# A change to a kernel

A Trainium2 kernel in raw Bass. Each change is traced through the code before it is run; then its result is given, and at the end why.

## The inputs

From the reference program:

~~~python
D_MODEL = 1024
BATCH = 1
SEQ = 512
DEPTH = 2
CHUNK = 64
N_META = 16
N_A_LAYERS = DEPTH // 2
N_B_LAYERS = DEPTH - N_A_LAYERS
CONV_W = 3
HEAD_DIM = 64
N_HEADS = D_MODEL // (2 * HEAD_DIM)
ROT_DIM = HEAD_DIM // 4
ROPE_THETA = 500000.0
Q_BLOCK = 128
N_GROUPS = 4
EXPERTS_PER_GROUP = 8
N_EXPERTS = N_GROUPS * EXPERTS_PER_GROUP
TOP_K = 2
D_EXPERT = 512
ROW_BLOCK = 128
EPS = 1e-6
kernel_name = "yoco_shortconv_diffattn_hiermoe"
_drawn_inputs = setup_inputs
def setup_inputs(seed: int = 0) -> dict:
    key = jax.random.key(seed)
    ks = jax.random.split(key, 24)
    d, f, e = D_MODEL, D_EXPERT, N_EXPERTS
    nrm = lambda k, shp, s: jax.random.normal(k, shp, jnp.float32) * s
    gain = lambda k, shp: 1.0 + 0.02 * jax.random.normal(k, shp, jnp.float32)
    return {
        "x": jax.random.normal(ks[0], (BATCH, SEQ, d), jnp.float32),
        "meta_tokens": nrm(ks[1], (N_META, d), 1.0),
        "a_norm": gain(ks[2], (N_A_LAYERS, d)),
        "a_w_in": nrm(ks[3], (N_A_LAYERS, d, 3 * d), d ** -0.5),
        "a_conv": nrm(ks[4], (N_A_LAYERS, CONV_W, d), CONV_W ** -0.5),
        "a_w_out": nrm(ks[5], (N_A_LAYERS, d, d), d ** -0.5),
        "kv_norm": gain(ks[6], (d,)),
        "w_kv": nrm(ks[7], (d, 2 * d), d ** -0.5),
        "b_norm": gain(ks[8], (N_B_LAYERS, d)),
        "b_w_q": nrm(ks[9], (N_B_LAYERS, d, d), d ** -0.5),
        "b_lambda": nrm(ks[10], (N_B_LAYERS, 4, HEAD_DIM), 0.1),
        "b_subln": gain(ks[11], (N_B_LAYERS, 2 * HEAD_DIM)),
        "b_w_out": nrm(ks[12], (N_B_LAYERS, d, d), d ** -0.5),
        "ffn_norm": gain(ks[13], (DEPTH, d)),
        "r_group": nrm(ks[14], (DEPTH, d, N_GROUPS), d ** -0.5),
        "r_group_b": nrm(ks[15], (DEPTH, N_GROUPS), 0.01),
        "r_expert": nrm(ks[16], (DEPTH, d, e), d ** -0.5),
        "r_expert_b": nrm(ks[17], (DEPTH, e), 0.01),
        "e_gate": nrm(ks[18], (DEPTH, e, d, f), d ** -0.5),
        "e_up": nrm(ks[19], (DEPTH, e, d, f), d ** -0.5),
        "e_down": nrm(ks[20], (DEPTH, e, f, d), f ** -0.5),
        "final_norm": gain(ks[21], (d,)),
    }
def setup_inputs(seed=0):
    import zlib
    import numpy as np
    out = dict(_drawn_inputs(seed))
    spreads = {}
    factors = {'b_norm': 3.684,
     'b_subln': 4.117,
     'r_group_b': 8.0,
     'r_expert_b': 3.019,
     'final_norm': 2.749}
    for name, (base, spread) in spreads.items():
        noise = np.random.default_rng([zlib.crc32(name.encode()), seed]).standard_normal(out[name].shape)
        drawn = base * np.exp(spread * noise) if base else spread * noise
        out[name] = __import__('jax').numpy.asarray(drawn.astype(out[name].dtype))
    for name, factor in factors.items():
        out[name] = (out[name] * factor).astype(out[name].dtype)
    return out
~~~

## The kernel

This version passes the check below. Parts that the changes do not touch are left out, as marked.

~~~python
import math
from contextlib import ExitStack
import concourse.bass as bass
from concourse import mybir
F32 = mybir.dt.float32
F32R = mybir.dt.float32r
U32 = mybir.dt.uint32
I32 = mybir.dt.int32
ALU = mybir.AluOpType
ACT = mybir.ActivationFunctionType
AX = mybir.AxisListType.X
P = 128
D = 1024
KC = D // P
SEQ, META = 512, 16
NX = SEQ // P
LEN = SEQ + META
HALF = LEN // 2
W = 512
FE = 512
FC = FE // P
G, EPG = 4, 8
E = G * EPG
HD, NH = 64, 8
ROT = HD // 4
EPS = 1e-6
LAM_INIT = 0.8 - 0.6 * math.exp(-0.3)
C = 64
# ... lines 29 to 31 left out
DH = D // 2
# ... lines 33 to 40 left out
U_KVQ = U_MOE0 + 3 * (E - len(LEAD))
# ... lines 42 to 47 left out
QUARTERS = 4
S_IN, S_AOUT = 0, 3 * KC
S_KVQ = S_AOUT + 2 * QUARTERS
S_BOUT = S_KVQ + 6 * QUARTERS
# ... lines 52 to 55 left out
for _name, _n in (("ident", P), ("upper", P), ("ones", P), ("iota", E), ("iota100", EPG),
                  ("more", (NBLK - 1) * E), ("cos", 5 * ROT), ("sin", 5 * ROT), ("row", 10), ("slot", C), ("half", 1), ("head", 1), ("eps", 1), ("minus_half", NH)):
# ... lines 58 to 60 left out
def rows(t):
    return P if t < NX else META
def cols(t):
    return (META + t * P, META + (t + 1) * P) if t < NX else (0, META)
class Tally:
    def __init__(self, eng, sem):
        self.eng, self.sem, self.n = eng, sem, 0
    def order(self, ins):
        ins.then_inc(self.sem, 1)
        self.n += 1
        self.eng.wait_ge(self.sem, self.n)
def build(nc, x, meta_tokens, a_norm, a_w_in, a_conv, a_w_out, kv_norm, w_kv, b_norm, b_w_q, b_lambda, b_subln,
          b_w_out, ffn_norm, r_group, r_group_b, r_expert, r_expert_b, e_gate, e_up, e_down, final_norm, table, out):
    with ExitStack() as ctx:
        def sb(name, shape, dt=F32):
            return ctx.enter_context(nc.sbuf_tensor(name, shape, dt))
        def sem(name):
            return ctx.enter_context(nc.semaphore(name))
        hn_dram = [nc.dram_tensor(f"hn_rows{l}", [(LEN, SEQ)[l], D], F32).ap() for l in range(2)]
# ... lines 80 to 82 left out
        with ExitStack() as names:
            parts = [names.enter_context(nc.sbuf_tensor(f"parts{i}", [P, n], F32R))
                     for i, n in enumerate([UNIT] * RING + [KC * LEN, KC * LEN, (NX + 1) * D, KC * LEN])]
        ring_parts, (act17_parts, front_parts, middle_parts, third_parts) = parts[:RING], parts[RING:]
        ring = sb("ring", [P, RING, UNIT])
        act17 = sb("act17", [P, KC * LEN])
        arena = sb("arena", [P, 2 * KC * LEN + (NX + 1) * D])
        h = sb("h", [P, NX + 1, D])
        nat = sb("nat", [P, 2, D])
        knat = sb("knat", [P, 2, W])
# ... lines 93 to 99 left out
        lam = sb("lam", [P, 8])
# ... lines 101 to 111 left out
        small = sb("small", [P, 64])
# ... lines 113 to 125 left out
        before = act17[:, 1024:1216].rearrange("p (c n) -> p c n", n=E)
# ... lines 127 to 133 left out
        kT = arena[:, 0:KC * LEN].rearrange("p (k n) -> p k n", k=KC)
        V = arena[:, KC * LEN:KC * LEN + 5 * D].rearrange("p (t n) -> p t n", n=D)
        third = arena[:, KC * LEN + 5 * D:]
        actT2 = third.rearrange("p (k n) -> p k n", k=KC)
        lead_w = arena[:, 0:2 * KC * LEN].rearrange("p (u n) -> p u n", u=2)[:, :, 0:UNIT]
        lead_down = arena[:, KC * LEN + 5 * D:KC * LEN + 5 * D + UNIT]
        tail = arena[:, KC * LEN + UNIT:KC * LEN + 5 * D]
# ... lines 141 to 150 left out
        va = KC * LEN
        c_gate = arena[:, va:va + 2 * LEN].rearrange("p (b n) -> p b n", b=2)
        cu = arena[:, va + 2 * LEN:va + 3 * LEN + 2]
        z = arena[:, va + 3 * LEN + 2:va + 4 * LEN + 2]
        chunks = lambda ap: ap.rearrange("p (k n) -> p k n", k=KC)
        act17_low = chunks(act17_parts[:, :])
        front_high = chunks(front_parts[:, :])
        third_part = chunks(third_parts[:, :])
# ... lines 159 to 167 stand in the diff
            if t == NX and k == 1:
                return square[0:META, :]
            return arena[0:rows(t), (2 * t + k) * D:(2 * t + k + 1) * D]
        def cst(name, r=P):
            a, n = CONST[name]
            return const[0:r, a:a + n]
        ident = cst("ident")
        ps = ctx.enter_context(nc.psum_tensor("ps", [P, 8, W], F32))
        flat = ps[:, :, :].rearrange("p b n -> p (b n)")
# ... lines 177 to 180 left out
        unit_used = sem("unit_used")
# ... lines 182 to 216 left out
        more_hot, more_tabled = [sem(f"more_hot{l}") for l in range(2)], [sem(f"more_tabled{l}") for l in range(2)]
        more_hidden, more_h_turned = [sem(f"more_hidden{l}") for l in range(2)], [sem(f"more_h_turned{l}") for l in range(2)]
        more_hT, more_down = [sem(f"more_hT{l}") for l in range(2)], [sem(f"more_down{l}") for l in range(2)]
        more_y, more_scattered = [sem(f"more_y{l}") for l in range(2)], [sem(f"more_scattered{l}") for l in range(2)]
        y_landed = [[sem(f"y_landed{l}{s}") for s in range(NX + 1 - l)] for l in range(2)]
# ... lines 222 to 228 stand in the diff
        heads_meaned, heads_rooted = sem("heads_meaned"), sem("heads_rooted")
        o_turned, oT_copied = sem("o_turned"), sem("oT_copied")
        final_landed, final_ready = sem("final_landed"), sem("final_ready")
        stored = [sem(f"stored{b}") for b in range(2)]
        block = ctx.enter_context(nc.Block())
# ... lines 234 to 241 left out
        SPLITS = {i: n + 1 for n, i in enumerate(SPLIT_ORDER)}
        B_OUT_AT = {n: S_BOUT + i for i, n in enumerate((1, 3, 5, 7, 9, 11, 13, 15))}
        JOBS = ([("k", f, t) for f in range(2) for t in range(NX + 1)]
                + [("v", f, t) for f in range(2) for t in range(NX + 1)]
                + [("q", f, t) for f in range(2) for t in range(NX)])
        O_BANK = [4] * (NX - 1) + [0]
        SPLIT_AFTER = {5 * u + q: S_KVQ + (u + 1) * QUARTERS + q for u in range(5) for q in range(QUARTERS)}
        ROT_JOBS = [p for p, j in enumerate(JOBS) if j[0] != "v"]
# ... lines 250 to 255 stand in the diff
                return ps[:, 2 * (n % 2):2 * (n % 2) + 2, 0:keys(i)]
            return flat[:, 0:4 * W].rearrange("p (c n) -> p c n", c=2)[:, :, 0:keys(i)]
        MADE = {m + 1 for m in range(U_AOUT, U_MOE0, 2)} | {m + 1 for m in range(U_KVQ, U_QT, 2)} | {m + 1 for m in range(U_BOUT, U_MOE1, 2)} | {U_QT}
        def landing(n):
            return 16 * sum(m not in MADE for m in range(n % RING, n + 1, RING))
# ... lines 261 to 273 left out
        def turned_rows(t):
            return flat[:, t % 2 * KC * P:(t % 2 + 1) * KC * P].rearrange("p (k n) -> p k n", k=KC)
# ... lines 276 to 308 left out
        def _(sp):
            free_at = {}
            def unit(n, src, **k):
                if n >= RING:
                    sp.wait_ge(unit_used, free_at[n % RING])
# ... lines 314 to 323 left out
            sp.dma_start(h[0:META, NX, :], meta_tokens).then_inc(x_landed[NX], 16)
            w_in = a_w_in[0].rearrange("(p k) n -> p k n", k=KC)
            for f in range(2):
                if f == 1:
                    sp.wait_ge(param_landed, 16 * N_PARAM)
                for s, part in enumerate((1, 2, 0)):
                    unit(U_IN + 3 * f + s, w_in[:, :, part * D + f * W:part * D + (f + 1) * W], k=KC)
            w_o = a_w_out[0].rearrange("(k p) n -> p k n", p=P)
            for f in range(2):
                split_unit(U_AOUT + 2 * f, w_o[:, :, f * W:(f + 1) * W])
# ... lines 334 to 336 left out
            def experts(layer):
                done = {"gate": 2, "up": 2, "down": 3}
                def load(ex, u, part, wait):
                    n = U_MOE[layer] + 3 * u + ORDER.index(part)
                    sp.wait_ge(unit_used, free_at[n % RING] if wait is None else wait)
                    expert_load(layer, part, bass.ds(ex, 1), ring[:, n % RING, :], ring_landed[n % RING])
                    free_at[n % RING] = U_MOE[layer] + 3 * (E - len(LEAD) - 2 + u) + done[part]
                def load_lead(ex):
                    i = LEAD.index(ex)
                    if i == 1:
                        for a in range(2):
# ... lines 348 to 351 left out
                            for b, part in enumerate(("gate", "up")):
                                expert_load(layer, part, bass.ds(ex, 1), lead_w[:, b, :], lead_landed, slice(a * UNIT // 2, (a + 1) * UNIT // 2))
                    else:
                        sp.wait_ge(lead_used, lead_done(layer, LEAD[i - 1]) + 1)
                        for b, part in enumerate(("gate", "up")):
# ... lines 357 to 367 left out
                else:
                    sp.wait_ge(av_done, len(STEPS))
                    expert_load(layer, "down", bass.ds(0, 1), lead_down, lead_down_landed)
                expert_load(layer, "up", bass.ds(0, 1), lead_w[:, 1, :], lead_landed)
                sp.wait_ge(unit_used, U_MOE[layer])
# ... lines 373 to 397 left out
            for f in range(4):
# ... lines 399 to 401 left out
                split_unit(U_KVQ + 2 * f, wkv[:, :, f * W:(f + 1) * W])
            wq = b_w_q[0].rearrange("(p k) n -> p k n", k=KC)
            for f in range(2):
                split_unit(U_KVQ + 8 + 2 * f, wq[:, :, f * W:(f + 1) * W])
            free_at[U_QT % RING] = U_QT + 1
            wo = b_w_out[0].rearrange("(k p) n -> p k n", p=P)
            for f in range(2):
                split_unit(U_BOUT + 2 * f, wo[:, :, f * W:(f + 1) * W])
# ... lines 410 to 418 left out
        def _(pool):
            def alone():
                pool.sem_inc(passed, 1)
            for i, g in enumerate((ffn_norm[0], kv_norm, ffn_norm[1], b_norm[0])):
# ... lines 423 to 439 left out
            def root_heads(i):
                pool.wait_ge(heads_meaned, i + 1)
                nc.gpsimd.tensor_tensor(small[:, 32:40], small[:, 24:32], cst("minus_half"), ALU.pow).then_inc(heads_rooted, 1)
                pool.wait_ge(heads_rooted, i + 1)
            def moe(layer):
# ... lines 445 to 451 left out
                def gather(b, column, n):
# ... lines 453 to 455 left out
                    pool.indirect_dma_start(nat[:, b, 0:DH], None, hn_halves[layer], bass.IndirectOffsetOnAxis(src_now[:, b:b + 1], 0),
                                            bounds_check=2 * (LEN, SEQ)[layer] - 1, oob_is_err=False).then_inc(gathered[layer][b], 16)
                def pair(q, first, last):
                    for u in range(2):
                        n = q * 4 + 2 + 2 * u if not last else q * 4 + 2 + u
                        if not last:
# ... lines 462 to 481 left out
                with pool.If(more > 0):
                    pool.wait_ge(more_steps[layer], MORE_STEPS)
                    pool.wait_ge(more_rows[layer], 2)
                    with pool.Fori(0, more) as b:
# ... lines 486 to 490 left out
                        pool.indirect_dma_start(nat[:, 0, 0:DH], None, hn_halves[layer], bass.IndirectOffsetOnAxis(src_now[:, 0:1], 0),
                                                bounds_check=2 * (LEN, SEQ)[layer] - 1, oob_is_err=False).then_inc(more_gathered[layer], 16)
# ... lines 493 to 498 left out
                for t in range(nt):
                    for k in range(2):
                        pool.dma_start(y_in(t, k), y_dram[layer][k * SPREAD + t * P:k * SPREAD + t * P + rows(t), :]
                                       ).then_inc(y_landed[layer][t], 16)
# ... lines 503 to 524 stand in the diff
            step = Tally(act, act_step)
            def root_mean_square(phase, t):
                r = rows(t)
                step.order(nc.scalar.activation(nat[0:r, t % 2, :], h[0:r, t, :], ACT.Square, scale=1.0 / math.sqrt(D),
                                                accum_out=ssq[0:r, t:t + 1]))
# ... lines 530 to 545 left out
            def weight_high(i):
# ... lines 547 to 551 left out
                elif n_high >= RING:
                    act.wait_ge(unit_used, n_high - RING + 1)
                if S_KVQ <= i < S_BOUT:
                    f, q = divmod(i - S_KVQ, QUARTERS)
                    for k in range(2):
                        part = src[:, k * W:(k + 1) * W]
# ... lines 558 to 560 left out
                nc.scalar.copy(high, src).then_inc(w_high_ready, 1)
            def act_high(i):
# ... lines 563 to 572 left out
                nc.scalar.copy(high, src).then_inc(act_high_ready, 1)
# ... lines 574 to 584 left out
            for j in range(KC):
# ... lines 586 to 590 left out
                nc.scalar.copy(c_gate[:, j % 2, :].rearrange("p (a n) -> p a n", a=2), ps[:, g:g + 2, 0:HALF]).then_inc(c_copied, 1)
# ... lines 592 to 599 left out
            def moe(layer):
# ... lines 601 to 605 left out
                for k in range(2):
# ... lines 607 to 609 left out
                    if (layer, k) == (0, 0):
                        act.wait_ge(lam_ready, 1)
                        nc.scalar.activation(lam[:, 2:4], lam[:, 0:2], ACT.Exp).then_inc(lam_exp, 1)
                def pair(q, early):
                    for u in range(2):
# ... lines 615 to 617 left out
                        else:
                            act.wait_ge(unit_used, ring_uses(layer, q, u, early) + 2)
                        nc.scalar.activation(silu[:, u, :], ps[:, 2 + u, 0:FE // 2], ACT.Silu).then_inc(silu_ready, 1)
                        act.wait_ge(hidden_turned, E * layer + q * 2 + u + 1)
                        nc.scalar.copy(hT[:, u, :], ps[:, 4 + u, 0:FE // 2]).then_inc(hT_ready, 1)
                        if lead:
                            act.wait_ge(lead_used, lead_done(layer, 2 * q + u) + 2)
                        else:
                            act.wait_ge(unit_used, ring_uses(layer, q, u, early) + 3)
                        if not first:
                            act.wait_ge(scattered[layer][u], q * 16)
                        nc.scalar.copy(y_out[:, u, :], ps[:, 6 + u, :]).then_inc(y_ready, 1)
# ... lines 630 to 634 left out
                with act.If(more > 0):
                    act.wait_ge(scattered[layer][0], 16 * PAIRS)
                    with act.Fori(0, more) as b:
                        act.wait_ge(more_up[layer], b + 1)
                        nc.scalar.activation(silu[:, 0, :], ps[:, 2, 0:FE // 2], ACT.Silu).then_inc(more_silu[layer], 1)
                        act.wait_ge(more_h_turned[layer], b + 1)
                        nc.scalar.copy(hT[:, 0, :], ps[:, 4, 0:FE // 2]).then_inc(more_hT[layer], 1)
                        act.wait_ge(more_down[layer], b + 2)
                        nc.scalar.copy(y_out[:, 0, :], ps[:, 6, :]).then_inc(more_y[layer], 1)
# ... lines 644 to 650 left out
            for p, (kind, f, t) in enumerate(JOBS):
                r = rows(t)
                act.wait_ge(proj_done, p + 1)
                if kind == "v":
                    if f == 0 and t == NX:
                        act.wait_ge(v_cleared, 1)
                    dst = V[0:r, t, f * W:(f + 1) * W]
                else:
                    n = ROT_JOBS.index(p)
# ... lines 660 to 664 left out
                nc.scalar.activation(dst, ps[0:r, 4 + p % 4, :], ACT.Copy, scale=rstd[0:r, t:t + 1]).then_inc(proj_copied, 1)
                if p in SPLIT_AFTER:
                    weight_high(SPLIT_AFTER[p])
            def copy_aT(n):
                i = STEPS[n][0]
# ... lines 670 to 679 stand in the diff
                    act.wait_ge(o_turned, i - 1)
                nc.scalar.copy(nat[:, i % 2, :], flat[:, 6 * W:8 * W]).then_inc(o_copied, 1)
                act.wait_ge(o_copied, i + 1)
                if i == 0:
                    act.wait_ge(rot_turned, len(ROT_JOBS))
# ... lines 685 to 687 left out
            for n, (i, hh) in enumerate(STEPS):
                if n >= NH and n % NH == 3:
                    copy_o(n // NH - 1)
                if n >= 3:
                    act.wait_ge(a_turned, n - 2)
                s = score_view(n)
# ... lines 694 to 700 stand in the diff
                    weight_high(B_OUT_AT[n])
            for n in range(len(STEPS) - 2, len(STEPS)):
                copy_aT(n)
            act.wait_ge(scores_done, 2 * len(STEPS))
            act_high(T_BOUT)
# ... lines 706 to 713 left out
        def _(pe):
            mm = nc.tensor.matmul
            def turn(phase, t):
# ... lines 717 to 720 left out
                for k in range(KC):
                    last = nc.tensor.transpose(flat[:, k * P:k * P + r], nat[0:r, t % 2, turned_from(k):(k // (KC // 2) + 1) * DH:KC // 2], ident[0:r, 0:r])
                last.then_inc(turned[phase], 1)
# ... lines 724 to 727 left out
            for j in range(KC):
                for s in range(3):
                    g = 3 * j + s
                    if g == 2:
                        pe.wait_ge(param_landed, 16 * N_PARAM)
                        nc.tensor.transpose(ps[:, 7, 0:3 * KC], stage_conv, ident[0:3 * KC, 0:3 * KC]).then_inc(conv_turned, 1)
# ... lines 734 to 741 left out
                    for k in range(KC):
                        for i, (w, acts) in enumerate(((high, front_high), (high, act17_low), (low, front_high))):
                            for a in range(2):
                                last = mm(ps[:, b + a, 0:HALF], w[:, k, :], acts[:, k, a * HALF:(a + 1) * HALF],
                                          start=(k == 0 and i == 0), stop=(k == KC - 1 and i == 2))
                    last.then_inc(in_done, 1)
                    if j % 4 == 3:
                        pe.wait_ge(in_done, g + 1)
                        pe.sem_inc(unit_used, 1)
            def product(bank, high, low, n, first_piece):
                w_low, w_high = (chunks(ring_parts[m % RING][:, :]) for m in (n, n + 1))
                for k in range(KC):
                    if first_piece is not None and k % 2 == 0:
                        pe.wait_ge(w_low_ready, SPLITS[first_piece + k // 2])
                    for i, (x, w) in enumerate(((high, w_high), (high, w_low), (low, w_high))):
                        last = mm(bank, x[:, k, :], w[:, k, :], start=(k == 0 and i == 0), stop=(k == KC - 1 and i == 2))
                return last
            def out_proj(layer, t):
# ... lines 760 to 766 left out
                for f in range(2):
                    last = product(ps[0:r, b + f, :], high, low, n + 2 * f, (S_AOUT, S_BOUT)[layer] + f * QUARTERS if t == 0 else None)
                last.then_inc(out_done, 1)
            def logits(layer, t):
# ... lines 771 to 773 left out
                for k in range(KC):
                    last = mm(ps[0:r, 2, t * (G + E):(t + 1) * (G + E)], actT[:, k, a:a + r], wr[:, layer, k, :],
                              start=(k == 0), stop=(k == KC - 1))
                last.then_inc(logits_done, 1)
            def gate_up(b, pair_w, halfway=None):
                for k in range(KC):
                    a, c = divmod(k, KC // 2)
                    x = xT[:, b, (2 * c + a) * C:(2 * c + a + 1) * C]
                    for f in range(2):
                        w = pair_w[:, :, k * FE:(k + 1) * FE].rearrange("p g (m q i) -> p g q m i", q=2, i=2)[:, :, f]
                        last = mm(ps[f * C:(f + 1) * C, 2 + b, :].rearrange("p (g m i) -> p g m i", g=2, i=2), x, w, start=(k == 0), stop=(k == KC - 1))
                    if halfway is not None and k == KC // 2 - 1:
                        last.then_inc(halfway, 1)
                return last
            def turn_block(b):
                pe.sem_inc(passed, 1)
                for c in range(KC // 2):
                    last = nc.tensor.transpose(ps[:, b, c * P:(c + 1) * P], nat[:, b, c:DH:KC // 2], ident)
                return last
            def turn_hidden(b):
                pe.sem_inc(passed, 1)
                for c in range(2):
                    last = nc.tensor.transpose(ps[:, 4 + b, c * P:(c + 1) * P], hidden[:, b, c:FE // 2:2], ident)
                return last
            def down(b, w):
                for f in range(FC):
                    a, c = divmod(f, 2)
                    for o in range(2):
                        last = mm(ps[o * C:(o + 1) * C, 6 + b, :], hT[:, b, (2 * c + a) * C:(2 * c + a + 1) * C],
                                  w[:, f * D + o * DH:f * D + (o + 1) * DH], start=(f == 0), stop=(f == FC - 1))
                return last
            def table_rows(column, nt):
                for n in range(2 * nt):
                    for f in range(2):
                        last = mm(ps[f * C:(f + 1) * C, 2, column:column + E], at_slot[:, n, :], row_of[:, n, :],
                                  start=(n == 0), stop=(n == 2 * nt - 1))
                return last
            def moe(layer):
                nt = tiles_of(layer)
                ph = 1 + 2 * layer
                for t in range(nt):
                    out_proj(layer, t)
                    if layer == 1 and t == 0:
                        pe.wait_ge(exp_done, 2 * len(STEPS))
# ... lines 818 to 821 left out
                    if t == nt - 1:
                        pe.wait_ge(out_done, (NX + 1) * layer + nt)
                        pe.sem_inc(unit_used, 4)
# ... lines 825 to 836 left out
                mm(ps[:, 3, 0:span], cst("ones"), before[:, 0:nt + 1, :].rearrange("p t e -> p (t e)"), start=False, stop=True
# ... lines 838 to 840 left out
                def pair(q, early, last_pair):
                    for u in range(2):
# ... lines 843 to 848 left out
                        else:
# ... lines 850 to 852 left out
                            gate_up(u, ring[:, gs:us + 1, :]).then_inc(unit_used, 2)
# ... lines 854 to 867 left out
                        else:
                            down(u, ring[:, ds, :]).then_inc(unit_used, 1)
# ... lines 870 to 877 left out
                with pe.If(more > 0):
                    pe.wait_ge(y_ready, E * layer + E)
                    pe.sem_inc(more_down[layer], 1)
# ... lines 881 to 895 left out
            def turn_stream(t):
# ... lines 897 to 900 left out
                for k in range(KC):
                    last = nc.tensor.transpose(turned_rows(t)[:, k, 0:r], h[0:r, t, k:D:KC], ident[0:r, 0:r])
                last.then_inc(turned[2], 1)
            def project(p):
                kind, f, t = JOBS[p]
# ... lines 906 to 912 left out
                last = product(ps[0:r, 4 + p % 4, :], high, low, U_KVQ + 2 * u, S_KVQ + u * QUARTERS if t == 0 else None)
                last.then_inc(proj_done, 1)
                if t == (NX - 1 if kind == "q" else NX):
                    pe.wait_ge(proj_done, p + 1)
                    pe.sem_inc(unit_used, 2)
            def turn_rot(n):
                _, f, t = JOBS[ROT_JOBS[n]]
                r = rows(t)
                pe.wait_ge(roped, n + 1)
                if n >= 2:
                    pe.wait_ge(rot_copied, n - 1)
                for c in range(4):
                    last = nc.tensor.transpose(ps[:, 2 + n % 2, c * P:c * P + r], knat[0:r, n % 2, c * P:(c + 1) * P], ident[0:r, 0:r])
                last.then_inc(rot_turned, 1)
# ... lines 927 to 929 left out
            for p in range(len(JOBS)):
# ... lines 931 to 933 left out
                while p >= NX - 1 and nrot < len(ROT_JOBS) and ROT_JOBS[nrot] <= p - 1:
                    turn_rot(nrot)
                    nrot += 1
            while nrot < len(ROT_JOBS):
                turn_rot(nrot)
                nrot += 1
# ... lines 940 to 971 stand in the diff
            def turn_o(i):
                pe.wait_ge(o_ready, i + 1)
                b = O_BANK[i]
                for k in range(KC):
                    last = nc.tensor.transpose(flat[:, b * W + k * P:b * W + (k + 1) * P], nat[:, i % 2, k * P:(k + 1) * P], ident)
                last.then_inc(o_turned, 1)
            pe.wait_ge(rot_copied, len(ROT_JOBS))
            pe.wait_ge(proj_copied, len(JOBS))
            last_n = len(STEPS) - 1
            for n in range(len(STEPS) + 3):
                if n <= last_n:
                    scores(n)
# ... lines 984 to 990 stand in the diff
                    turn_a(n - 2)
                if n >= 3:
                    weigh(n - 3)
            moe(1)
        @block.vector
        def _(dve):
            v = nc.vector
            step = Tally(dve, dve_step)
            order = step.order
            def rstd_tile(phase, t):
                r = rows(t)
                dve.wait_ge(squared, 5 * phase + t + 1)
                v.reciprocal(rstd[0:r, t:t + 1], ssq[0:r, t:t + 1]).then_inc(rstd_ready, 1)
            def gained(dst, t, g):
                r = rows(t)
                return v.tensor_tensor(dst, flat[:, 0:KC * P].rearrange("p (k n) -> p k n", k=KC)[:, :, 0:r],
                                       bcast(gain[:, g, :], r, 2), ALU.mult)
# ... lines 1008 to 1028 left out
            order(v.tensor_scalar(gain[:, 4, :], gain[:, 4, :], HD ** -0.5, None, ALU.mult))
            lp = stage_lam.rearrange("p (a b d) -> p a b d", a=2, b=2)
            order(v.tensor_tensor(lp[:, :, 0, :], lp[:, :, 0, :], lp[:, :, 1, :], ALU.mult))
            v.tensor_reduce(lam[:, 0:2], lp[:, :, 0, :], AX, ALU.add).then_inc(lam_ready, 1)
            order(v.tensor_scalar(subln[:, :], subln[:, :], 1.0 - LAM_INIT, None, ALU.mult))
            order(v.memset(cu[:, 0:2], 0.0))
            halves = lambda ap: ap.rearrange("p (a n) -> p a n", a=2)
            for j in range(KC):
# ... lines 1037 to 1039 left out
                if j == 0:
                    dve.wait_ge(conv_turned, 1)
                    v.tensor_copy(conv[:, :], ps[:, 7, 0:3 * KC]).then_inc(conv_ready, 1)
# ... lines 1043 to 1045 left out
                v.tensor_tensor(halves(cu[:, 2:]), halves(c_gate[:, j % 2, :]), ps[:, b:b + 2, 0:HALF], ALU.mult).then_inc(u_taken, 1)
# ... lines 1047 to 1049 left out
                order(v.tensor_scalar(z, cu[:, 0:LEN], conv[:, j:j + 1], None, ALU.mult))
                for k in (1, 2):
                    order(v.scalar_tensor_tensor(z, cu[:, k:k + LEN], conv[:, k * KC + j:k * KC + j + 1], z, ALU.mult, ALU.add))
# ... lines 1053 to 1058 left out
                v.tensor_tensor(halves(actT2[:, j, :]), halves(z), ps[:, b:b + 2, 0:HALF], ALU.mult).then_inc(b_taken, 1)
# ... lines 1060 to 1063 left out
            def first_max(vals, n, width, top, index, onehot):
# ... lines 1065 to 1068 left out
                order(v.scalar_tensor_tensor(tmp, tmp, -100.0, bcast(cst("iota100")[:, 0:width], n, 1), ALU.mult, ALU.add))
                order(v.tensor_reduce(index, tmp, AX, ALU.min))
                order(v.tensor_tensor(onehot, iota, bcast(index, width, 2), ALU.is_equal))
            def moe(layer):
                nt = tiles_of(layer)
                ph = 1 + 2 * layer
                def add_tile(t):
                    r, b = rows(t), 4 + 2 * (t % 2)
                    dve.wait_ge(out_done, (NX + 1) * layer + t + 1)
                    v.tensor_tensor(h[0:r, t, :], h[0:r, t, :], flat[0:r, b * W:(b + 2) * W], ALU.add).then_inc(mixed, 1)
# ... lines 1079 to 1090 left out
                lg = ps[:, 2, 0:nt * (G + E)].rearrange("p (t n) -> p t n", t=nt)
                if nt > NX:
                    order(v.memset(logit[:, NX, :], 0.0))
                    v.tensor_tensor(logit[0:META, NX, :], lg[0:META, NX, :], rbias[0:META, layer, :], ALU.add).then_inc(dve_step, 1)
                    step.n += 1
                order(v.tensor_tensor(logit[:, 0:NX, :], lg[:, 0:NX, :], bcast(rbias[:, layer, :], NX, 1), ALU.add))
# ... lines 1097 to 1126 left out
                dve.sem_inc(members, 1)
# ... lines 1128 to 1151 left out
                def row_numbers(table, t3, dst, src, note):
                    add, row, fold = (t3[:, c, :] for c in range(3))
# ... lines 1154 to 1166 left out
                def pair(q, last):
                    for u in range(2):
                        dve.wait_ge(silu_ready, E * layer + q * 2 + u + 1)
                        v.tensor_tensor(hidden[:, u, :], silu[:, u, :], ps[:, 2 + u, FE // 2:], ALU.mult).then_inc(hidden_ready, 1)
                        if not (last and u == 1):
# ... lines 1172 to 1180 left out
                with dve.If(more > 0):
# ... lines 1182 to 1192 left out
                    mo(v.tensor_tensor_scan(run, spread, spread, 0.0, ALU.add, ALU.bypass))
                    for b in range(MAXMORE):
                        mo(v.tensor_scalar(spread, run, float(b), None, ALU.is_le))
                        mo(v.tensor_reduce(small[0:1, 16 + b:17 + b], spread, AX, ALU.add))
                    mo(v.tensor_copy(more_i[:, 0, :], small[0:1, 16:16 + MAXMORE]))
                    mo(v.tensor_scalar(more_i[:, 1, :], more_i[:, 0, :], E - 1, None, ALU.bitwise_and))
                    assert n0 == MORE_STEPS
                    for b in range(1, NBLK):
                        if b > 1:
                            dve.wait_ge(more_tabled[layer], b - 1)
                        mo(v.tensor_scalar(rank_b[:, 0:2 * nt], ranks, -float(b * C), None, ALU.add))
# ... lines 1204 to 1206 left out
                    for ins in row_numbers(ps[:, 2, 0:(NBLK - 1) * E], tab_more, dst_more, src_more, mo):
                        ins.then_inc(more_rows[layer], 1)
                    with dve.Fori(0, more) as b:
# ... lines 1210 to 1212 left out
                        v.tensor_tensor(hidden[:, 0, :], silu[:, 0, :], ps[:, 2, FE // 2:], ALU.mult).then_inc(more_hidden[layer], 1)
                dve.nop()
            def combine(layer, t):
                r = rows(t)
                dve.wait_ge(y_landed[layer][t], 32)
                order(v.scalar_tensor_tensor(h[0:r, t, :], y_in(t, 0), gate[0:r, 0, t:t + 1], h[0:r, t, :], ALU.mult, ALU.add))
                v.scalar_tensor_tensor(h[0:r, t, :], y_in(t, 1), gate[0:r, 1, t:t + 1], h[0:r, t, :], ALU.mult, ALU.add
# ... lines 1220 to 1229 left out
            def rotate(n):
                p = ROT_JOBS[n]
                _, f, t = JOBS[p]
# ... lines 1233 to 1236 left out
                X = knat[0:r, n % 2, :].rearrange("p (g d) -> p g d", d=HD)[:, :, 0:ROT]
# ... lines 1238 to 1242 left out
                order(v.tensor_tensor(A, X, cc, ALU.mult))
                order(v.tensor_tensor(B[:, :, 0:hr], X[:, :, hr:], ss[:, :, 0:hr], ALU.mult))
                order(v.tensor_tensor(B[:, :, hr:], X[:, :, 0:hr], ss[:, :, hr:], ALU.mult))
                v.tensor_tensor(X, A, B, ALU.add).then_inc(roped, 1)
            def take_rot(n):
                kind, f, t = JOBS[ROT_JOBS[n]]
                r = rows(t)
                dve.wait_ge(rot_turned, n + 1)
                dst, a = (kT, cols(t)[0]) if kind == "k" else (qT, t * P)
                src = ps[:, 2 + n % 2, :].rearrange("p (c n) -> p c n", c=4)[:, :, 0:r]
                v.tensor_copy(dst[:, 4 * f:4 * f + 4, a:a + r], src).then_inc(rot_copied, 1)
            for p in range(len(JOBS)):
                if p in ROT_JOBS:
                    n = ROT_JOBS.index(p)
# ... lines 1257 to 1261 left out
            take_rot(len(ROT_JOBS) - 1)
            dve.wait_ge(lam_exp, 1)
            order(v.tensor_tensor(lam[:, 4:5], lam[:, 3:4], lam[:, 2:3], ALU.subtract))
            order(v.tensor_scalar(lam[:, 5:6], lam[:, 4:5], -LAM_INIT, None, ALU.add))
            def maxima(n):
                i = STEPS[n][0]
                s = score_view(n)
                for c0, c1 in ((0, 2),) if i < NX - 1 else ((0, 1), (1, 2)):
                    dve.wait_ge(scores_done, 2 * n + c1)
                    order(v.memset(s[0:HD, c0:c1, keys(i) - HD:keys(i)], -3.4028235e38))
                    o = 4 + 2 * (n % 2)
# ... lines 1273 to 1290 stand in the diff
                v.tensor_tensor(o, o, bcast(small[:, 32:40], P, 2), ALU.mult).then_inc(o_ready, 1)
            def take_o(i):
                dve.wait_ge(o_turned, i + 1)
                v.tensor_scalar(actT[:, :, i * P:(i + 1) * P], flat[:, O_BANK[i] * W:(O_BANK[i] + 2) * W].rearrange("p (k n) -> p k n", k=KC), subln[:, :], None,
                                ALU.mult).then_inc(oT_copied, 1)
            for n in range(len(STEPS)):
# ... lines 1297 to 1299 left out
                if n >= NH and n % NH == 4:
                    mean_heads(n // NH - 1)
                if n >= NH and n % NH == 5:
                    norm_heads(n // NH - 1)
                if n >= NH and n % NH == 7:
                    take_o(n // NH - 1)
                if n - 1 in B_OUT_AT:
                    weight_low(B_OUT_AT[n - 1])
            difference(len(STEPS) - 1)
# ... lines 1309 to 1315 left out
            for t in range(NX):
# ... lines 1317 to 1319 left out
                order(v.reciprocal(rstd[:, t:t + 1], ssq[:, t:t + 1]))
                v.scalar_tensor_tensor(result[:, t, :], h[:, t, :], rstd[:, t:t + 1], final_gain, ALU.mult, ALU.mult).then_inc(final_ready, 1)
_INS = ["x", "meta_tokens", "a_norm", "a_w_in", "a_conv", "a_w_out", "kv_norm", "w_kv", "b_norm", "b_w_q", "b_lambda", "b_subln",
        "b_w_out", "ffn_norm", "r_group", "r_group_b", "r_expert", "r_expert_b", "e_gate", "e_up", "e_down", "final_norm"]
def constants():
# ... lines 1325 to 1329 left out
    put("ident", np.eye(P))
# ... lines 1331 to 1338 left out
    for i in range(NX):
        pos[i] = META + i * P + np.arange(P)
    pos[NX, :META] = np.arange(META)
# ... lines 1342 to 1345 left out
    put("eps", EPS)
    put("minus_half", -0.5)
    row = np.arange(5)[None, :] * P + np.arange(P)[:, None]
    there = row < LEN
# ... lines 1350 to 1352 left out
    put("head", (np.arange(P)[:, None] < META))
# ... lines 1354 to 1371 left out
~~~

## The check

Each version is built for the chip and then run in the instruction-level simulator with its race detector on. The run must end, and the outputs must be finite and agree with the reference within bounds. A version can fail by a data race, a semaphore race, a deadlock, NaN or inf, wrong values, a read of memory that it has not written, or a refusal by the build. The simulator fills memory that was never written with NaN and refuses most reads of bytes that still belong to an earlier tile. The race detector takes semaphore waits and drains, with what follows from them, as order. Queue order serves between TensorE's matmuls and transposes, except in the row-tile case below; on another engine it does not order a compute instruction's write after an earlier compute instruction's read, whatever the distance. It also counts as data races, when nothing orders them, two engines on one PSUM bank and 32-partition quadrant, reads included; two matmuls from different row tiles of one tiling mode into one bank and quadrant; and two Pool instructions in which different Q7 cores both read or both write the same 16 partitions, the cores being counted from each operand's start partition. A wait on an engine's compute instruction covers its earlier compute instructions. Most reads of SBUF or PSUM bytes last written under another tensor's name are refused, padding included.

## Change 1, to the kernel above

~~~diff
--- before.py
+++ after.py
@@ -159,9 +159,7 @@
         w_high = middle_parts[:, 4 * LEN + 2:4 * LEN + 2 + 2 * UNIT // 4].rearrange("p (b k n) -> p b k n", b=2, k=KC)
         qT = chunks(ring[:, U_QT % RING, :])
         prob = third[:, 0:6 * LEN].rearrange("p (b c n) -> p b c n", b=3, c=2)
-        probT = (h[:, NX, 4 * P:8 * P], third[:, 6 * LEN:6 * LEN + 4 * P])
-        metaT = third[:, 6 * LEN + 4 * P:6 * LEN + 6 * P].rearrange("p (b n) -> p b n", b=2)
-        q_pad = h[:, NX, 0:4 * P].rearrange("p (b c n) -> p b c n", b=2, c=2)
+        probT = (h[:, NX, 0:5 * P], third[:, 6 * LEN:6 * LEN + 5 * P])
         final_gain = knat[:, :, :].rearrange("p b n -> p (b n)")
         square = final_gain
         def y_in(t, k):
@@ -222,7 +220,7 @@
         combined = [sem(f"combined{l}") for l in range(2)]
         proj_done, proj_copied = sem("proj_done"), sem("proj_copied")
         roped, rot_turned, rot_copied = sem("roped"), sem("rot_turned"), sem("rot_copied")
-        v_cleared, pads_clear, q_padded = sem("v_cleared"), sem("pads_clear"), sem("q_padded")
+        v_cleared = sem("v_cleared")
         scores_done, max_ready, exp_done = sem("scores_done"), sem("max_ready"), sem("exp_done")
         a_ready, a_turned, aT_copied, av_done = sem("a_ready"), sem("a_turned"), sem("aT_copied"), sem("av_done")
         o_copied, o_squared, o_ready = sem("o_copied"), sem("o_squared"), sem("o_ready")
@@ -250,6 +248,7 @@
         STEPS = [(i, hh) for i in range(NX) for hh in range(NH)]
         def keys(i):
             return META + P * (i + 1)
+        prob_sum = small[:, 40:64].rearrange("p (b n) -> p b n", n=8)[:, 0:3:2, :]
         def score_view(n):
             i = STEPS[n][0]
             if i < NX - 1:
@@ -503,22 +502,8 @@
             moe(0)
             pool.wait_ge(combined[0], NX + 1)
             nc.gpsimd.memset(V[:, NX, :], 0.0).then_inc(v_cleared, 1)
-            pool.wait_ge(proj_done, len(JOBS))
-            nc.gpsimd.memset(metaT, 0.0).then_inc(pads_clear, 1)
-            nc.gpsimd.memset(q_pad, 0.0).then_inc(pads_clear, 1)
-            pool.wait_ge(pads_clear, 2)
-            pool.wait_ge(rot_copied, len(ROT_JOBS))
-            for n, (i, hh) in enumerate(STEPS):
-                if n >= 2:
-                    pool.wait_ge(scores_done, 2 * (n - 1))
-                for c in range(2):
-                    nc.gpsimd.tensor_copy(q_pad[c * HD:(c + 1) * HD, n % 2, c, :], qT[c * HD:(c + 1) * HD, hh, i * P:(i + 1) * P]
-                                          ).then_inc(q_padded, 1)
-                if n >= NH and n % NH == 5:
-                    pool.wait_ge(q_padded, 2 * n + 2)
-                    root_heads(n // NH - 1)
-            pool.wait_ge(q_padded, 2 * len(STEPS))
-            root_heads(NX - 1)
+            for i in range(NX):
+                root_heads(i)
             moe(1)
         @block.scalar
         def _(act):
@@ -670,10 +655,7 @@
                 act.wait_ge(a_turned, n + 1)
                 if n >= 2:
                     act.wait_ge(av_done, n - 1)
-                else:
-                    act.wait_ge(pads_clear, 2)
-                nc.scalar.copy(probT[n % 2][:, 0:(i + 1) * P], flat[:, 4 * W:4 * W + (i + 1) * P]).then_inc(aT_copied, 1)
-                nc.scalar.copy(metaT[0:META, n % 2, :], flat[0:META, 5 * W:5 * W + P]).then_inc(aT_copied, 1)
+                nc.scalar.copy(probT[n % 2][:, 0:(i + 2) * P], flat[:, 4 * W:4 * W + (i + 2) * P]).then_inc(aT_copied, 1)
             def copy_o(i):
                 act.wait_ge(av_done, NH * (i + 1))
                 if i >= 2:
@@ -694,7 +676,7 @@
                 for c in range(2):
                     act.wait_ge(max_ready, 2 * n + c + 1)
                     nc.scalar.activation(prob[:, n % 3, c, 0:keys(i)], s[:, c, :], ACT.Exp, bias=small[:, 4 + 2 * (n % 2) + c:5 + 2 * (n % 2) + c],
-                                         accum_out=small[:, 48 + 2 * (n % 3) + c:49 + 2 * (n % 3) + c]).then_inc(exp_done, 1)
+                                         accum_out=(prob_sum[:, i % 2, hh:hh + 1], small[:, 48 + n % 3:49 + n % 3])[c]).then_inc(exp_done, 1)
                 if n >= 2:
                     copy_aT(n - 2)
                 if n in B_OUT_AT:
@@ -940,32 +922,31 @@
             def scores(n):
                 i, hh = STEPS[n]
                 s = score_view(n)
-                pe.wait_ge(q_padded, 2 * n + 2)
                 for c in range(2):
                     if i == NX - 1:
                         pe.wait_ge(exp_done, 2 * n - 1 + c)
                     elif n >= 2 and c == 0:
                         pe.wait_ge(exp_done, 2 * (n - 1))
-                    q = q_pad[:, n % 2, c, :]
+                    q = qT[c * HD:(c + 1) * HD, hh, i * P:(i + 1) * P]
                     for a in range(0, keys(i), W):
                         b = min(a + W, keys(i))
-                        last = mm(s[:, c, a:b], q, kT[:, hh, a:b], start=True, stop=True)
+                        last = mm(s[:, c, a:b], q, kT[c * HD:(c + 1) * HD, hh, a:b], start=True, stop=True)
                     last.then_inc(scores_done, 1)
             def turn_a(n):
                 i = STEPS[n][0]
                 pe.wait_ge(a_ready, n + 1)
                 if n >= 1:
-                    pe.wait_ge(aT_copied, 2 * n)
+                    pe.wait_ge(aT_copied, n)
                 for j in range(i + 1):
                     nc.tensor.transpose(flat[:, 4 * W + j * P:4 * W + (j + 1) * P], prob[:, n % 3, 0, META + j * P:META + (j + 1) * P], ident)
-                nc.tensor.transpose(ps[:, 5, 0:P], prob[:, n % 3, 0, 0:P], ident).then_inc(a_turned, 1)
+                nc.tensor.transpose(flat[:, 4 * W + (i + 1) * P:4 * W + (i + 2) * P], prob[:, n % 3, 0, 0:P], ident).then_inc(a_turned, 1)
             def weigh(n):
                 i, hh = STEPS[n]
-                pe.wait_ge(aT_copied, 2 * n + 2)
+                pe.wait_ge(aT_copied, n + 1)
                 if hh == 0 and i >= 1:
                     pe.wait_ge(o_copied, i)
                 o = flat[:, 6 * W + hh * P:6 * W + (hh + 1) * P]
-                mm(o, metaT[:, n % 2, :], V[:, NX, hh * P:(hh + 1) * P], start=True, stop=False)
+                mm(o, probT[n % 2][:, (i + 1) * P:(i + 2) * P], V[:, NX, hh * P:(hh + 1) * P], start=True, stop=False)
                 for j in range(i + 1):
                     last = mm(o, probT[n % 2][:, j * P:(j + 1) * P], V[:, j, hh * P:(hh + 1) * P], start=False, stop=(j == i))
                 last.then_inc(av_done, 1)
@@ -984,7 +965,7 @@
                 if n == last_n:
                     pe.sem_inc(unit_used, 1)
                 if NH <= n <= last_n and n % NH == 7:
-                    pe.wait_ge(aT_copied, 2 * (n - 2))
+                    pe.wait_ge(aT_copied, n - 2)
                     turn_o(n // NH - 1)
                     pe.wait_ge(oT_copied, n // NH)
                 if 2 <= n <= last_n + 2:
@@ -1273,18 +1254,20 @@
                     v.tensor_reduce(small[:, o + c0:o + c1], s[:, c0:c1, :], AX, ALU.max, negate=True).then_inc(max_ready, c1 - c0)
             def difference(n):
                 k = keys(STEPS[n][0])
-                o = 48 + 2 * (n % 3)
+                i, hh = STEPS[n]
+                ratio, second = small[:, 12:13], small[:, 48 + n % 3:49 + n % 3]
                 dve.wait_ge(exp_done, 2 * n + 2)
                 if n:
                     dve.wait_ge(a_ready, n)
-                order(v.reciprocal(small[:, 12:14], small[:, o:o + 2]))
-                order(v.tensor_scalar(prob[:, n % 3, 1, 0:k], prob[:, n % 3, 1, 0:k], small[:, 13:14], lam[:, 5:6], ALU.mult, ALU.mult))
-                v.scalar_tensor_tensor(prob[:, n % 3, 0, 0:k], prob[:, n % 3, 0, 0:k], small[:, 12:13], prob[:, n % 3, 1, 0:k],
+                order(v.tensor_scalar(ratio, prob_sum[:, i % 2, hh:hh + 1], second, lam[:, 5:6], ALU.mult, ALU.mult))
+                v.scalar_tensor_tensor(prob[:, n % 3, 0, 0:k], prob[:, n % 3, 1, 0:k], ratio, prob[:, n % 3, 0, 0:k],
                                        ALU.mult, ALU.add).then_inc(a_ready, 1)
             def mean_heads(i):
                 dve.wait_ge(o_squared, i + 1)
                 order(v.tensor_reduce(small[:, 16:24], square.rearrange("p (h d) -> p h d", d=P), AX, ALU.add))
-                v.tensor_scalar(small[:, 24:32], small[:, 16:24], 1.0 / P, EPS, ALU.mult, ALU.add).then_inc(heads_meaned, 1)
+                sums = prob_sum[:, i % 2, :]
+                order(v.scalar_tensor_tensor(small[:, 24:32], sums, EPS, sums, ALU.mult, ALU.mult))
+                v.scalar_tensor_tensor(small[:, 24:32], small[:, 16:24], 1.0 / P, small[:, 24:32], ALU.mult, ALU.add).then_inc(heads_meaned, 1)
             def norm_heads(i):
                 dve.wait_ge(heads_rooted, i + 1)
                 o = nat[:, i % 2, :].rearrange("p (h d) -> p h d", d=P)
~~~

### Trace

1. The hunks in order.
 - Buffers: `probT` becomes `h[:, NX, 0:5P]` and `third[:, 6*LEN:6*LEN+5P]`; `metaT` and `q_pad` go.
 - Semaphores: `pads_clear` and `q_padded` go; `v_cleared` stays.
 - `prob_sum`: a view of `small[:, 40:64]`, groups 0 and 2.
 - Pool: the memsets and q copies go; four `root_heads` calls remain.
 - ACT `copy_aT`: one copy of `(i+2)*P` columns from bank 4 onward, one `aT_copied` per step.
 - ACT exp: new `accum_out` columns.
 - PE `scores`: 64-partition operands straight from `qT` and `kT`.
 - PE `turn_a`, `weigh`: the meta block sits after the others; the waits are halved.
 - PE before `turn_o`: the wait becomes `n - 2`.
 - DVE `difference`, `mean_heads`: new arithmetic for the softmax normalisation.

2. Space in `probT`. `third` holds KC*LEN = 4224 floats. `prob` takes 6*528 = 3168, and 3168+640 = 3808 fits. `h[:, NX, 0:640]` fits in 1024. For i=3 the copy is 5*128 = 640 columns, exactly the width. The first write to each waits `a_turned`, which follows every projection and stream transpose on PE. ACT's own earlier read of `h[0:META, NX]` for the squares is closed by `step.order`. Rewriting waits `av_done, n - 1`, which covers `weigh(n-2)`.

3. Does the meta product pick up foreign keys? The block is the transpose of prob columns 0:128, so its rows 16..127 are keys 16..127, no longer zero. It multiplies `V[:, NX, :]`, which Pool clears on all 128 partitions before ACT, after `act.wait_ge(v_cleared, 1)`, fills rows 0:16. Rows 16..127 therefore contribute finite times zero. Every prob column 0:128 is written, since keys(0) = 144. The suspicion closes at `memset(V[:, NX, :], 0.0)`.

4. Row tiles. Component c=0 reads partitions 0:64 and c=1 reads 64:128, so they are different row tiles. The Trainium skill's PSUM page says that two row tiles into one bank and quadrant collide. For i<3, n=0 uses banks 0 and 1, and n=1 uses banks 2 and 3; c=0 always takes the even bank and c=1 the odd one. For i=3, c=0 takes banks 0,1 and c=1 takes banks 2,3. The transition: n=22 left c=1 in bank 1, and n=24 c=0 writes bank 1 after `exp_done, 47`, which is the exp of n=23 c=0 and lies after n=22's exps. n=23 c=0 used bank 2, and n=24 c=1 writes it after `exp_done, 48`. No unordered pair. Both operands of each matmul start on the same partition, 0 or 64, and `rot_copied, len(ROT_JOBS)` covers the producers of both.

5. Banks 4 and 5. For i=0..2 the transposes end by column 512 of bank 4; for i=3 the meta block starts exactly at bank 5. At n=15, `turn_o(0)` waits `aT_copied` 13, meaning copies 0..12 are done, and `turn_a(12)` was the last issued. `oT_copied` is then waited before `turn_a(13)`. `turn_a(n)` waits n copies and `weigh(n)` waits n+1. At n=31 these are 31 and 32, and 32 copies are issued. The counts close without deadlock.

6. The release of qT. `scores(31)` is followed at once by `pe.sem_inc(unit_used, 1)`. Before, Pool alone read qT and PE had waited for it; now the matmuls read qT, and a sequencer increment with no completion wait or drain before it is no completion signal. Can SP overwrite the slot early? `free_at[U_QT % RING] = U_QT + 1` is met by this increment. In `experts(1)` SP passes `sp.wait_ge(av_done, len(STEPS))`, whose last increment is on `weigh(31)`, behind `scores(31)`, and then `sp.wait_ge(unit_used, U_MOE[layer])`. Loads printed as following these waits are ordered. The ring loads themselves are in omitted lines, so a load placed earlier cannot be excluded entirely; the printed lines show no race.

7. Pool. `root_heads(i)` waits `heads_meaned, i+1`; `norm_heads(i)` waits `heads_rooted, i+1`. DVE rewrites `small[:, 24:32]` for i+1 only after that wait. Pool rewrites 32:40 for i+1 only after `mean_heads(i+1)`, which follows `norm_heads(i)` on DVE. Pool's entry into `moe(1)` still waits for the fourth mean.

8. Columns of `small`. `prob_sum` covers 40:48 for even i and 56:64 for odd i; `second` covers 48:51; `ratio` is 12; maxima use 4:8; heads use 16:40. None overlap. The exp of n=16 overwrites `prob_sum` slot 0, whose last reader `mean_heads(0)` ran at n=12. Its wait on `max_ready` for n=16 is incremented by DVE after that, assuming `maxima(16)` runs in its own trip (lines 1297 to 1299 are left out). Column 48+n%3 is rewritten three steps later, after `a_turned, n - 2`, which follows `a_ready` for n-3. The in-place chains use `order`, and `ratio` is rewritten only after `dve.wait_ge(a_ready, n)`.

9. The arithmetic of `difference`. Let S0, S1 be the exp sums and E0, E1 the exp tiles. The old result is E0/S0 + lam5*E1/S1, with `v.reciprocal` of both sums. The new one computes E0 + ratio*E1 and leaves the common factor S0 to the head norm. Equality up to S0 requires ratio = lam5*S0/S1.

10. Does the code give that? `second` is `small[:, 48 + n % 3]`, written as `accum_out` of the c=1 exp, hence S1 itself. The line is `order(v.tensor_scalar(ratio, prob_sum[...], second, lam[:, 5:6], ALU.mult, ALU.mult))`, hence ratio = S0*S1*lam5. The diff removes `v.reciprocal(small[:, 12:14], ...)` and nothing else inverts column 48+n%3 between the exp and this read. Both operations are multiplies. The second map is thus too heavy by S1 squared. With each row's maximum subtracted, S1 is at least about 1 and at most 528.

11. Could the norm cancel it? `mean_heads` forms sum(o²)/P + EPS*S0², which matches a common factor S0 exactly: o*S0/sqrt(S0²*(m+EPS)). It removes only a factor common to both maps. A wrong relative weight changes the direction of the head vector: the output tends to the negated second map instead of the difference. The values stay finite, as S0*S1 is at most about 2.8e5 and the squares remain far below the fp32 limit.

12. Ranking. The missing inversion of S1 is met in every step on every schedule and reaches the output through `norm_heads`, `b_w_out` and the residual stream, then the routing of layer 1. The qT release is only possible, and the printed waits cover it. Row tiles, banks, counts and buffers close. The forecast is a run that ends with finite but wrong values.

Verdict before the run: it gives wrong values (chance of passing: 3 in 100).

### Result

The version failed with a data race.

~~~text
RaceCondition: Single-core race (core 0)
WRITE(ring) without proper synchronization with prior op READ(ring) which is PE instruction #3562, but this WRITE is only synchronized with PE instructions through #3550. The current op is SDMA packets on HWDGE queue of SP (qSPDynamicHW) engines 0,1,2,3,4,5,6,7,8,9,10,11,12,13,14,15 (#122 on engine 0).
Prior Instruction I-5759 :  PE Matmult out=[dt.float32@ps_set+512:[[4096, 128], [1, 16]]] in=[dt.float32@arena_set+4208:[[13568, 64], [1, 16]], dt.float32@ring_set+20352:[[24576, 64], [1, 128]]] start_tensor_calc=True stop_tensor_calc=True tile_size=(64, 128) tile_position=(0, 0)  update:S[scores_done]++1
Current Instruction I-242 :  SP DMACopy wait:S[unit_used]>=107 out=[dt.float32@ring_set+16384:[[24576, 128], [1, 4096]]] in=[dt.float32@in_e_up_set+17301504:[[4096, 128], [1, 4096]]] queue=qSPDynamicHW mode=Copy oob_is_err=True cce_op=AluOpType.bypass single_packet=False ant_dge_precooked=True  update:S[ring_landed4]+=16
~~~

## Trying a fix

The prior op is `scores(31)`, c=0, last piece: `ring+20352` is slot 4 (16384) plus 7*512+384, PSUM column 512 is the 16-key tail, and both operands hold 64 partitions. SP's `e_up` DMA overwrites that slot after only `unit_used>=107`, which is `free_at[U_QT % RING] = U_QT + 1`. The change made PE read `qT` directly, instead of Pool's finished copies, but left `pe.sem_inc(unit_used, 1)` right behind `scores(n)`. A sequencer increment does not wait for matmuls, so SP is ordered only through PE #3550, before #3562. The release must follow completion of all 64 scores; waiting at the increment serves every consumer of the slot. Separately, `difference` gives `ratio` as S0*S1*lam5, whereas leaving out the common factor S0 needs S0*lam5/S1; the reciprocal of `second` must return.

~~~diff
--- before.py
+++ after.py
@@ -964,4 +964,5 @@
                     scores(n)
                 if n == last_n:
+                    pe.wait_ge(scores_done, 2 * len(STEPS))
                     pe.sem_inc(unit_used, 1)
                 if NH <= n <= last_n and n % NH == 7:
@@ -1260,5 +1261,6 @@
                 if n:
                     dve.wait_ge(a_ready, n)
-                order(v.tensor_scalar(ratio, prob_sum[:, i % 2, hh:hh + 1], second, lam[:, 5:6], ALU.mult, ALU.mult))
+                order(v.reciprocal(ratio, second))
+                order(v.tensor_scalar(ratio, ratio, prob_sum[:, i % 2, hh:hh + 1], lam[:, 5:6], ALU.mult, ALU.mult))
                 v.scalar_tensor_tensor(prob[:, n % 3, 0, 0:k], prob[:, n % 3, 1, 0:k], ratio, prob[:, n % 3, 0, 0:k],
                                        ALU.mult, ALU.add).then_inc(a_ready, 1)
~~~

`scores_done` reaches 64 on the last score matmul, already issued when PE waits, so the release follows every read of `qT` and no cycle arises. The `unit_used` count is unchanged. `ratio` becomes lam5*S0/S1; both writes use `order` and follow the wait for the previous `a_ready`, while the head norm removes S0 with its scaled epsilon. A further ordering fault in left-out lines remains possible, but the printed counts and spans close, so passing is likely. Chance of passing: 88 in 100.

The patched version passed the check.

The pass confirms that the two hunks together satisfy the check; the patched version was not run on a chip. The wait makes the increment mean completion, so it cures the race. The direct `qT` reads stay. Neither hunk was tested alone, so the need for the `v.reciprocal` hunk rests on the arithmetic.

## Why change 1 failed

The deciding rule is on the Trainium skill's PSUM page: a sequencer increment can fire while a matmul is in flight. Before the change, PE passed `pe.wait_ge(q_padded, 2 * n + 2)`, so Pool's reads of `qT` were complete before the release. A chip is exposed too: late matmuls could read expert weights as queries. How often DMA latency would hide this was not run.

For the second fault, the head norm cancels only a factor common to both maps.

The trace in hindsight. Step 6 had the right place and the right rule, then closed it with `sp.wait_ge(av_done, len(STEPS))`. That wait is printed in an `else` branch before a load into `lead_down`, and orders only what SP issues after it. It was assumed to precede the reuse of the `qT` slot. The call of that load stands in left-out lines; the message shows that its own wait is `unit_used>=107` and that SP was ordered only through PE instruction #3550.

With SP's waits where they stand, the increment itself had to mean completion, because `load` waits on nothing but `unit_used`, for a count taken from `free_at` or passed in as `wait`. `project` showed the pattern: `pe.wait_ge(proj_done, p + 1)` before `pe.sem_inc(unit_used, 2)`.

Step 12 consequently ranked the race as "only possible" and covered, and forecast a run that ends with wrong values, whereas the race stopped it.

Steps 9 to 11 hold. They describe a second fault, whose values no run shows because the race stopped the run; the patched version removes it with `v.reciprocal(ratio, second)`.

To carry over. When a change moves the last reads of a ring slot from one engine to another, check that the increment releasing the slot means that the new reader's reads are complete: it is attached to the last reading instruction or to a later compute instruction of the same engine, or it follows a completion wait or a drain that covers that instruction. A wait elsewhere in the loader helps only if it precedes that very load.
